# A change to a kernel

A Trainium2 kernel in raw Bass. Each change is traced through the code before it is run; then its result is given, and at the end why.

## The inputs

From the reference program:

~~~python
D_MODEL = 1024
BATCH = 1
SEQ = 512
DEPTH = 1
GRID_W = 64
POOL_WINDOWS = (2, 4, 8, 16)
POOL_WIDTH = D_MODEL // 2
POOL_GROUP = POOL_WIDTH // len(POOL_WINDOWS)
ATTN_HEADS = 8
HEAD_DIM = (D_MODEL // 2) // ATTN_HEADS
ATTN_WIDTH = ATTN_HEADS * HEAD_DIM
MIX_WIDTH = POOL_WIDTH + ATTN_WIDTH
WIN_ROWS_MAX = 8
WIN_COLS = 16
N_EXPERTS = 16
EC_CAPACITY = 2
D_EXPERT = 2 * D_MODEL
PLE_DIM = 256
RMS_EPS = 1e-6
DEPTH_2 = 2
N_A_LAYERS = DEPTH_2 // 2
N_B_LAYERS = DEPTH_2 - N_A_LAYERS
EPS = 1e-6
CHUNK = 128
A_WIDTH = 2 * D_MODEL
A_GROUP_WIDTH = 256
A_GROUPS = A_WIDTH // A_GROUP_WIDTH
HEAD_DIM_2 = 128
DILATED_GROUPS = ((128, 1), (512, 4), (2048, 16))
N_GROUPS = len(DILATED_GROUPS)
Q_HEADS_PER_GROUP = D_MODEL // HEAD_DIM_2
KV_HEADS_PER_GROUP = 2
Q_PER_KV = Q_HEADS_PER_GROUP // KV_HEADS_PER_GROUP
N_Q_HEADS = N_GROUPS * Q_HEADS_PER_GROUP
N_KV_HEADS = N_GROUPS * KV_HEADS_PER_GROUP
B_WIDTH = Q_HEADS_PER_GROUP * HEAD_DIM_2
BAND = 128
def setup_inputs(seed=0):
    out = dict(first_inputs(seed))
    for name, value in second_inputs(seed + 1).items():
        if name != "x":
            out[name + "_2"] = value
    return out
def setup_inputs(seed=0):
    import zlib
    import numpy as np
    out = dict(_drawn_inputs(seed))
    spreads = {}
    factors = {'norm_mix': 4.053,
     'pool_scale': 4.054,
     'q_norm': 8.0,
     'k_norm': 8.0,
     'rpb': 5.334,
     'norm_ffn': 4.328,
     'norm_ple': 8.0,
     'norm_ple_post': 6.953,
     'a_ada_b_2': 8.0,
     'a_norm_g_2': 6.822,
     'a_sgu_g_2': 8.0,
     'a_b_spatial_2': 8.0,
     'kv_ada_b_2': 8.0,
     'kv_norm_g_2': 8.0,
     'k_norm_g_2': 8.0,
     'b_ada_b_2': 8.0,
     'b_norm_g_2': 8.0,
     'b_q_norm_g_2': 8.0}
    for name, (base, spread) in spreads.items():
        noise = np.random.default_rng([zlib.crc32(name.encode()), seed]).standard_normal(out[name].shape)
        drawn = base * np.exp(spread * noise) if base else spread * noise
        out[name] = __import__('jax').numpy.asarray(drawn.astype(out[name].dtype))
    for name, factor in factors.items():
        out[name] = (out[name] * factor).astype(out[name].dtype)
    return out
~~~

## The kernel

This version passes the check below. Parts that the changes do not touch are left out, as marked.

~~~python
from contextlib import ExitStack
import numpy as np
import concourse.bass as bass
from concourse import mybir
P = 128
D = 1024
KD = D // P
S = 512
NT = S // P
HD1, H1 = 64, 8
ROWS, COLS = 8, 64
WIN = 16
NE, CAP, F = 16, 64, 2048
H2, NG, KV2 = 8, 3, 2
EPS = 1e-6
NEG = -1e30
RING = 4
SLAB = 2048
SLABS_E = 24
RING_E = 12
ADDS = 8 * (NE + 1)
F32, F32R, BF16 = mybir.dt.float32, mybir.dt.float32r, mybir.dt.bfloat16
ALU = mybir.AluOpType
ACT = mybir.ActivationFunctionType
AX = mybir.AxisListType
COL_ROWS = (("norm_mix", KD), ("norm_ple", KD), ("a_norm_g_2", KD), ("kv_norm_g_2", KD),
# ... lines 27 to 29 left out
COL = {}
# ... lines 31 to 34 left out
NCOL = _n
# ... lines 36 to 50 left out
    def window(t, kts):
        c = 16 * t + 15 - i // ROWS
        start = np.clip(c - WIN // 2, 0, COLS - WIN)
        kc = (np.concatenate([16 * k + np.arange(16) for k in kts]))
        ok = (kc[None, :] >= start[:, None]) & (kc[None, :] < start[:, None] + WIN)
        return np.repeat(np.where(ok, 0.0, NEG), ROWS, axis=1)
# ... lines 57 to 60 left out
        lo = np.clip(t - w // 2, 0, S - 1)
        hi = np.clip(t + (w - w // 2) - 1, 0, S - 1)
        cnt.append(1.0 / (hi - lo + 1))
    return early, late, wins, np.stack(cnt).astype(np.float32)
def bass_kernel(nc, a, out):
# ... lines 66 to 70 left out
    rpb_wide = nc.dram_tensor("rpb_wide", (ROWS, H1 * ROWS, 63), F32, kind="Internal").ap()
    with ExitStack() as ctx:
        base = (nc.sbuf_base + 31) // 32 * 32
        def at(name, kb, shape, dt=F32):
            return nc.alloc_sbuf_tensor_at(name, shape, dt, offset=base + int(kb * 1024))
        X = at("x_res", 0, [P, NT, D])
        RAW = [at(f"raw{i}", 16 + 8 * i, [P, SLAB]) for i in range(RING)]
        WHI = [at(f"w_hi{i}", 48 + 8 * i, [P, SLAB], F32R) for i in range(2)]
        WLO = [at(f"w_lo{i}", 64 + 8 * i, [P, SLAB], F32R) for i in range(2)]
        AH = at("act_hi", 80, [P, KD, S], F32R)
        AL = at("act_lo", 96, [P, KD, S], F32R)
        BH = at("mix_hi", 112, [P, KD, S], F32R)
        BL = at("mix_lo", 128, [P, KD, S], F32R)
        E_PLACES = (24, 32, 40, 56, 72, 112, 120, 16, 48, 64, 172, 180)
        WE = [at(f"w_expert{i}", kb, [P, SLAB]) for i, kb in enumerate(E_PLACES)]
        _bh, _ah, _q2 = (at(f"x_norm{k}", k, [P, NT, D]) for k in (112, 80, 176))
        XNORM = (_bh, _ah, _bh, _bh, _q2, _q2)
        FULL = [at(f"full{i}", 144 + 2 * i, [P, S]) for i in range(2)]
        SQ = [at(f"square{i}", 148 + 2 * i, [P, S]) for i in range(2)]
        ROWS_IN = at("param_rows", 140, [P, P])
        UP = at("u_padded", 152, [P, 4, S + 16])
# ... lines 92 to 94 left out
        BIAS = at("bias_master", 184.5, [P, H1 * ROWS, 48])
        RPB = at("rpb_padded", 132, [H1, 15, 63])
# ... lines 97 to 101 left out
        DT = at("pool_d", 90, [P, 4, S])
        WP = at("w_pool_sb", 98, [P, 4, P])
        CNT = at("cnt_row", 100, [P, 512])
# ... lines 105 to 108 left out
        XE = at("chosen", 96, [P, KD // 2, P])
        XG = at("gathered_rows", 98, [P, 512])
        HT = at("hidden_t", 100, [P, KD, P])
        GSIL = at("gate_silu", 104, [P, D])
        HR = at("hidden_rows", 108, [P, D])
        Y = at("expert_out", 132, [P, 512])
        SELG = at("sel_gated", 136, [P, NT, P])
        SELT = at("sel_gated_t", 138, [P, S])
        SEL = at("sel", 140, [P, NT, CAP])
        GROW = at("gain_row", 152, [P, D])
        E_ = at("ple_e", 156, [P, NT, D])
        PH = at("p_hi", 172, [P, 2, S], F32R)
        PL = at("p_lo", 176, [P, 2, S], F32R)
        PTOK = at("p_tok", 180, [P, NT, 256])
        WORK = [at(f"topk_work{i}", 184 + 2 * i, [NE, S]) for i in range(2)]
        MASK = at("topk_mask", 188, [NE, S])
        RANK = at("topk_rank", 190, [NE, S])
        WR = at("w_router_sb", 192, [P, KD, NE])
        AFF = at("affinity", 192.5, [P, NT, NE + 1])
        POS = at("position", 193, [P, NT, NE + 1])
        VV = at("v_rows", 152, [P, NT, 2 * D])
        WST = at("w_spatial_t", 184, [P, 8, P])
        WS_IN = at("w_spatial_in", 128, [P, 8, P])
        ACC2 = at("ada_acc2", 188, [P, D])
        GATE_B = at("gate_b", 192, [P, D])
        BS = [at(f"b_spatial{i}", 196 + 0.5 * i, [P, P]) for i in range(2)]
# ... lines 135 to 142 left out
        DG = [at(f"diag{i}", 164 + 6 * i, [P, NG * NT, P]) for i in range(2)]
# ... lines 144 to 147 left out
        GATE_A = at("gate_a", 197, [P, D])
        CE = at("const_early", 201, [P, 3 * P + CAP])
        CL = at("const_late", 202.75, [P, 5 * P])
        CW = at("const_wins", 202.75, [P, 896 + P], BF16)
        PCOL = at("param_cols", 205.25, [P, P])
        ONES = at("ones", 205.75, [P, P])
        ST = at("stats", 206.25, [P, 160])
# ... lines 155 to 157 left out
        def st(i, n=1):
            return ST[:, i:i + n]
        SS, MS, STD, RSTD = st(0, 4), st(4, 4), st(8, 4), st(12, 4)
        QG1, KG1, QG2, KG2 = st(16), st(17), st(18), st(19)
        CSIL, CEXP = st(20, 8), st(28, 8)
        NM = [st(36), st(37)]
        RS = [st(38), st(39)]
        RR = [st(40), st(41)]
        EPSC = st(42)
        ESS, ERSTD = st(44, 4), st(48, 4)
        ADC = {k: st(56 + 8 * i, 8) for i, k in enumerate(("a_add", "a_mul", "kv_add", "kv_mul", "b_add", "b_mul"))}
        ADT = st(104, 8)
        SSV = st(112, 16)
        def pcol(name, k=0, n=1):
            return PCOL[:, COL[name] + k:COL[name] + k + n]
        NORM_MUL = {0: lambda k: pcol("norm_mix", k), 2: lambda k: pcol("norm_ple", k),
                    3: lambda k: ADC["a_mul"][:, k:k + 1], 4: lambda k: ADC["kv_mul"][:, k:k + 1],
                    5: lambda k: ADC["b_mul"][:, k:k + 1]}
        NORM_ADD = {3: lambda k: ADC["a_add"][:, k:k + 1], 4: lambda k: ADC["kv_add"][:, k:k + 1],
                    5: lambda k: ADC["b_add"][:, k:k + 1]}
        def bc(ap, off, n):
            return bass.AP(ap.tensor, ap.offset + off, [[0, P], [1, n]])
        def spread(ap, n):
            return bass.AP(ap.tensor, ap.offset, [list(ap.ap[0]), list(ap.ap[1]), [0, n]])
        def repeat(ap, n):
            return bass.AP(ap.tensor, ap.offset, [list(ap.ap[0]), [0, n], list(ap.ap[1])])
        def ada_done(i):
            return 11 * (i // 4) + 3 * (i % 4) + 2 if i >= 0 else 0
        FOLD0 = 3
        def fold_done(i):
            return 2 * (i - 4 * FOLD0 + 1)
        stream, n_of, before = [], {"W": [], "A": []}, {}
        def slab(kind, src):
            stream.append((src, kind, len(n_of[kind])))
            n_of[kind].append(len(stream) - 1)
            return len(n_of[kind]) - 1
        def fm_src(w, c0):
            return w.rearrange("(k p) n -> p k n", p=P)[:, :, c0:c0 + 256]
        def tm_src(w, k0, c0):
            return w.rearrange("(k p) n -> p k n", p=P)[:, k0:k0 + 4, c0:c0 + 512]
        def wide_src(w, k0, c0):
            return w.rearrange("(k p) n -> p k n", p=P)[:, k0:k0 + 2, c0:c0 + D]
# ... lines 200 to 202 left out
        def ada_slabs(n):
            for _ in range(n):
                if len(n_of["A"]) < len(ada_src):
                    slab("A", ada_src[len(n_of["A"])])
        def tm_slabs(w, k0=0, cols=2, c0=0):
            return [[slab("W", tm_src(w, k0 + 4 * s, c0 + 512 * h)) for s in range(2)] for h in range(cols)]
        w_in, w_a, w_b = a["w_in"][0], a["a_w_in_2"][0], a["b_w_in_2"][0]
        W_IN = []
# ... lines 211 to 213 left out
        W_V = tm_slabs(w_in, 0, 1, 1536)
        W_OUT = tm_slabs(a["w_out"][0], 0, 1)
        ada_slabs(8)
        W_OUT += tm_slabs(a["w_out"][0], 0, 1, 512)
        W_PROJ = slab("W", wide_src(a["w_ple_proj"][0], 0, 0))
        N_E = len(stream)
        W_PGATE = tm_slabs(a["w_ple_gate"][0])
        W_AV = []
# ... lines 222 to 226 left out
        W_AU, W_AZ, W_AO = [], [], []
# ... lines 228 to 236 left out
        W_K = [slab("W", fm_src(a["w_kv_2"], 256 * g)) for g in range(NG)]
        W_VK = [slab("W", fm_src(a["w_kv_2"], 768 + 256 * g)) for g in range(NG)]
        W_Q = [[slab("W", fm_src(w_b, 1024 * g + 256 * i)) for i in range(4)] for g in range(NG)]
        W_Z = [slab("W", fm_src(w_b, 3072 + 256 * i)) for i in range(4)]
        W_BO = tm_slabs(a["b_w_out_2"][0])
        order, fills, count = [], {}, {"act": 0, "dve": 0}
        ring0 = [0]
        def note(key, eng):
            count[eng] += 1
            fills[key] = (len(order), eng, count[eng], ring0[0])
            order.append(key)
        def note_norm(k):
            for kc in range(KD):
                note(("norm", k, kc), "act")
            if k == 1:
                note(("logits",), "dve")
        def note_attn(tag, n):
            for j in range(n + 3):
                if j < n:
                    note((tag + "s", j), "dve")
                if 2 <= j < n + 2:
                    note((tag + "t", j - 2), "act")
                if j >= 3:
                    note((tag + "o", j - 3), "dve")
                if tag == "a1" and j == 12:
                    note(("ada", 1), "dve")
# ... lines 263 to 275 left out
        note(("ada", 2, 0), "dve")
        note(("ada", 2, 1), "dve")
        for g in range(4):
            note(("pool", g), "act")
        for c in range(4):
            note(("ot1", c), "act")
        for h in range(2):
            for t in range(NT):
                note(("wout", h, t), "dve")
        note_norm(1)
        note(("aff_t",), "dve")
        for c in range(2):
            note(("pt", c), "act")
        for h in range(2):
            for t in range(NT):
                note(("proj", h, t), "act")
        note(("pos_t",), "dve")
        N_BEFORE_E, ring0[0] = len(order), len(order)
        COUNT_BEFORE_E = dict(count)
# ... lines 295 to 306 left out
        for g in range(8):
# ... lines 308 to 310 left out
                note(("az", g, c), "act")
            for c in range(2):
                note(("am", g, c), "dve")
            if g in (1, 3):
                note(("ada", 5 + g // 2), "dve")
            if g == 7:
                note(("ada", 7, 0), "dve")
# ... lines 318 to 345 left out
            note(("wg", g), "dve")
        for h in range(H2):
            note(("comb", h), "dve")
            if h + 2 < H2:
                note(("z", h + 2), "act")
        for h in range(2):
            for t in range(NT):
                note(("bo", h, t), "dve")
        def bank(key):
            i, _, _, r0 = fills[key]
            return PS[(i - r0) % 8]
        def fill_no(key):
            return fills[key][0] + 1
        PS = [ctx.enter_context(nc.psum_tensor(f"bank{i}", [P, 512], F32)) for i in range(8)]
        def sem(name):
            return ctx.enter_context(nc.semaphore(name))
# ... lines 362 to 364 left out
        e_loaded = [sem(f"expert_loaded{i}") for i in range(RING_E)]
        place_free = sem("expert_place_free")
        filled = sem("bank_filled")
        freed = {"act": sem("bank_read_by_act"), "dve": sem("bank_read_by_dve")}
        ada_step, ada_fold = sem("ada_step"), sem("ada_folded")
        s_const, s_rows, s_x = sem("consts_loaded"), sem("rows_loaded"), sem("x_loaded")
        s_wins, s_ga, s_wp, s_cnt = sem("windows_loaded"), sem("gate_a_bias"), sem("w_pool_loaded"), sem("counts_loaded")
        s_rpb, s_pad, s_bias = sem("rpb_loaded"), sem("rpb_zeroed"), sem("bias_loaded")
        s_init, s_cols, s_csil, s_cexp = sem("dve_init"), sem("cols_ready"), sem("c_silu"), sem("c_exp")
        n_sq, n_ms, n_sqrt, n_rstd, n_xn = (sem(x) for x in ("norm_sq", "norm_ms", "norm_sqrt", "norm_rstd", "norm_x"))
        f_hi, f_lo = sem("split_hi"), sem("split_lo")
        h_sq, h_rec = sem("head_sq"), sem("head_rec")
        p_step = sem("pool_step")
        a_nm, a_exp, a_rr = sem("neg_max"), sem("exp_done"), sem("row_rec")
# ... lines 379 to 388 left out
        def tm_used(ws, key):
            halves[0] += 1
            used_by[ws[0]] = (half_used, halves[0])
            used_by[ws[1]] = (filled, fill_no(key))
# ... lines 393 to 418 left out
        def slot(n):
            return n % RING
        def down_slab(i):
            return 4 * (i % 2) + i // 2
        def e_last(kb):
            return NE * SLABS_E - RING_E + E_PLACES.index(kb) + 1
        def raw3(n, k):
            return RAW[slot(n)][:, :].rearrange("p (k n) -> p k n", k=k)
        def tile_of(ap, g, t):
            if g == 0:
                return ap[:, t * P:(t + 1) * P]
            return ap.rearrange("p (i r) -> p r i", r=NT)[:, t, :]
        def to_order(ap, g):
            return ap if g == 0 else ap.rearrange("p (i r) -> p r i", r=NT)
        def in_order(ap, g):
            return ap if g == 0 else ap.rearrange("p (r i) -> p r i", r=NT)
        KEYS1 = {0: (0, 1), 1: (0, 1, 2), 2: (1, 2, 3), 3: (2, 3)}
        WINC = {0: 384, 1: 0, 2: 0, 3: 640}
        BJ = {0: 16, 1: 0, 2: 0, 3: 0}
        def item1(j):
            tr, h = ITEMS1[j]
            t = NT - 1 - tr
            kts = KEYS1[t]
            return tr, t, h, kts, len(kts) * P
        def item2(g, j):
            t, h = j // H2, j % H2
            kts = (t - 1, t) if g == 0 and t > 0 else (t,)
            return t, h, kts, len(kts) * P
        slopes = [2.0 ** (-8.0 * (i + 1) / (NG * H2)) for i in range(NG * H2)]
        LGX = at("logits_x", 193.5, [P, NT, NE])
        FSM = at("ffn_small2", 194, [P, 64])
        RMX, RSM, RRC = FSM[:, 0:4], FSM[:, 4:8], FSM[:, 8:12]
        POSC, AFFC, POSN = FSM[:, 12:16], FSM[:, 20:24], FSM[:, 28:32]
        M8 = FSM[0:NE, 32:40]
        ONEROW = bass.AP(ONES.ap().tensor, ONES.ap().offset, [[ONES.ap().ap[0][0], NE], [0, S]])
        V_NORMED, MERGED = 7, 14
        e_sq, v_sq, g_act, x_mul, s_ada, zeroed, g_mul = sem("e_sq"), sem("v_sq"), sem("gmlp_act"), sem("x_mul"), sem("ada_scaled"), sem("zeroed"), sem("gated_values")
        def k2_final(dve, head_final, j):
            g = j // 2
            head_final(("k2", j), ("k2ss", j), 8 + j, pcol("k_norm_g_2"), in_order(K2[:, g, j % 2, :], g),
                       lambda x: to_order(x, g))
        def q2_final(dve, head_final, g, j):
            head_final(("q2", g, j), ("q2ss", g, j), 14 + 8 * g + j, QG2, in_order(Q2[:, j, :], g),
                       lambda x: to_order(x, g))
        block = ctx.enter_context(nc.Block())
        @block.sync
        def _(sp):
# ... lines 466 to 473 left out
            def load(n):
                src, _, _ = stream[n]
                if n >= RING:
                    _, kind, i = stream[n - RING]
                    if kind == "W":
                        sp.wait_ge(lo_ready, i + 1)
                    elif i < 4 * FOLD0:
                        sp.wait_ge(ada_step, ada_done(i))
                    else:
                        sp.wait_ge(ada_fold, fold_done(i))
                sp.dma_start(raw3(n, src.shape[1]), src).then_inc(loaded[slot(n)], 16)
            for n in range(N_E - 1):
                load(n)
                if n == 1:
                    sp.dma_start(CW[:, :], c_wins).then_inc(s_wins, 16)
                    sp.dma_start(GATE_A[:, :], bc(a["a_ada_b_2"], 2 * D, D)).then_inc(s_ga, 16)
            sp.wait_ge(filled, fill_no(("pool", 3)))
            sp.dma_start(GROW[:, :], bc(a["norm_ffn"], 0, D)).then_inc(s_grow, 16)
            sp.dma_start(CL[:, :], c_late).then_inc(s_late, 16)
# ... lines 493 to 497 left out
            def load_expert(e, i, place):
                if i < 16:
                    src = (wg, wu)[i // 8][e, :, i % 8:i % 8 + 1, :]
                else:
                    src = wd[e, down_slab(i - 16)]
                sp.dma_start(WE[place][:, :].rearrange("p (k n) -> p k n", k=1 if i < 16 else 2), src
                             ).then_inc(e_loaded[place], 16)
            for g in range(RING_E):
# ... lines 506 to 508 left out
                if g == 3:
                    sp.wait_ge(filled, fill_no(("wout", 1, 3)))
                if g == 7:
                    sp.wait_ge(lo_ready, W_PROJ + 1)
                if g == 8:
                    sp.wait_ge(filled, fill_no(("proj", 1, 3)))
                if g == 11:
                    sp.wait_ge(k_step, 5 + 16 + 3)
# ... lines 517 to 615 left out
        POOL_STEPS = 1 + 2 + 3 + 4 + 2 * 4
        @block.tensor
        def _(pe):
            mm = nc.tensor.matmul
            at_fill = [0]
            def begin(key):
                assert order[at_fill[0]] == key, (order[at_fill[0]], key)
                at_fill[0] += 1
                i, _, _, r0 = fills[key]
                if i - r0 >= 8:
                    _, eng, n, _ = fills[order[i - 8]]
                    pe.wait_ge(freed[eng], n)
                return bank(key)
# ... lines 629 to 642 left out
            def slab_ready(w):
                pe.wait_ge(lo_ready, w + 1)
                return WHI[w % 2], WLO[w % 2]
            def fm_chunk(w, c, key, ah, al, f0=None):
                hi, lo = slab_ready(w)
                b = begin(key)
                for kc in range(KD):
                    if f0 is not None:
                        pe.wait_ge(f_lo, f0 + kc + 1)
                    cols = slice(kc * 256 + c * P, kc * 256 + (c + 1) * P)
                    mm(b[:, :], hi[:, cols], ah[:, kc, :], start=(kc == 0), stop=False)
                    mm(b[:, :], hi[:, cols], al[:, kc, :], start=False, stop=False)
                    last = mm(b[:, :], lo[:, cols], ah[:, kc, :], start=False, stop=(kc == KD - 1))
                last.then_inc(filled, 1)
# ... lines 657 to 677 left out
            def head_squares(key, j, ones_ap):
                pe.wait_ge(h_sq, j + 1)
                b = begin(key)
                mm(b[:, :], ones_ap, SQ[j % 2][:, :], start=True, stop=True).then_inc(filled, 1)
            def ada_ready(b_):
                if b_ < FOLD0:
                    pe.wait_ge(ada_step, ada_done(4 * b_ + 3))
                else:
                    pe.wait_ge(ada_fold, fold_done(4 * b_ + 3))
            def ada_cols(b_, acc):
                ada_ready(b_)
                b = begin(("ada", b_))
                for c in range(KD):
                    last = mm(b[:, c:c + 1], acc[:, c * P:(c + 1) * P], ONES[:, 0:1], start=True, stop=True)
                last.then_inc(filled, 1)
            def ada_rows(b_, acc):
                ada_ready(b_)
                for h in range(2):
                    b = begin(("ada", b_, h))
                    mm(b[:, :], ONES[:, :], acc[:, h * 512:(h + 1) * 512], start=True, stop=True).then_inc(filled, 1)
# ... lines 698 to 793 left out
            HALF = (slice(0, CAP), slice(CAP, P))
            def gather():
                for t in range(NT):
                    for x in range(2):
                        last = mm(PS[5][HALF[x], :], SEL[:, t, :], XNORM[1][:, t, x * 512:(x + 1) * 512],
                                  start=(t == 0), stop=(t == NT - 1), skip_group_check=True)
                last.then_inc(m_x, 1)
            def turn_chosen():
                for c in range(KD // 2):
                    last = nc.tensor.transpose(PS[6][:, c * P:(c + 1) * P], XG[:, c * P:(c + 1) * P], ident)
                last.then_inc(m_xt, 1)
            def turn_selection():
                for t in range(NT):
                    last = nc.tensor.transpose(PS[7][:, t * P:(t + 1) * P], SELG[:, t, :], ident)
                last.then_inc(m_s, 1)
            def turn_hidden(half):
                for j in range(4):
                    q, k = 2 * half + j // 2, j % 2
                    cols = HR[:, q * 256:(q + 1) * 256].rearrange("p (c k) -> p k c", k=2)[:, k, :]
                    last = nc.tensor.transpose(PS[half][:, j * P:(j + 1) * P], cols, ident)
                last.then_inc(m_h, 1)
            def expert_in(place, k, b0):
                for n in range(2):
                    for x in range(2):
                        r = slice(x * D + n * 512, x * D + (n + 1) * 512)
                        last = mm(PS[b0 + n][HALF[x], :], XE[:, k % 4, HALF[k // 4]], WE[place][:, r],
                                  start=(k == 0), stop=(k == KD - 1), skip_group_check=True)
                last.then_inc(e_used, 1)
            def expert_out(place, i):
                q, half = i // 2, i % 2
                for k in range(2):
                    for x in range(2):
                        r = slice(k * D + x * 512, k * D + (x + 1) * 512)
                        last = mm(PS[4][HALF[x], :], HT[:, 2 * q + k, HALF[half]], WE[place][:, r],
                                  start=(i == 0 and k == 0), stop=(i == 7 and k == 1), skip_group_check=True)
                last.then_inc(e_used, 1)
            def combine(t, base_):
                if t:
                    pe.wait_ge(d_add, base_ + 2 * t)
                for x in range(2):
                    mm(PS[6 + x][:, :], SELT[HALF[x], t * P:(t + 1) * P], Y[HALF[x], :], start=True, stop=True
                       ).then_inc(m_c, 1)
# ... lines 836 to 989 left out
        JUNK = at("junk", 148, [P, D])
        @block.scalar
        def _(act):
            for t in range(NT):
                act.dma_start(X[:, t, :], a["x"][0, t * P:(t + 1) * P, :]).then_inc(s_x, 16)
            split_at, f = [0], [0]
            def split_upto(w_last):
                while split_at[0] <= w_last:
                    w = split_at[0]
                    n = n_of["W"][w]
                    act.wait_ge(loaded[slot(n)], 16 * (n // RING + 1))
                    if w >= 2:
                        act.wait_ge(*used_by[w - 2])
                    nc.scalar.copy(WHI[w % 2][:, :], RAW[slot(n)][:, :]).then_inc(hi_ready, 1)
                    split_at[0] += 1
            def take(key):
                act.wait_ge(filled, fill_no(key))
                return bank(key)
            def stats(k, x_ready):
                for t in range(NT):
                    act.wait_ge(*x_ready(t))
                    nc.scalar.activation(XNORM[k][:, t, :], X[:, t, :], ACT.Square, accum_out=SS[:, t:t + 1]
                                         ).then_inc(n_sq, 1)
                    act.wait_ge(n_ms, 4 * k + t + 1)
                    nc.scalar.activation(STD[:, t:t + 1], MS[:, t:t + 1], ACT.Sqrt).then_inc(n_sqrt, 1)
            def full(key, out_ap=None, in_ap=None, mul=1.0, add=0.0):
                b = take(key)
                if f[0] >= 2:
                    act.wait_ge(f_lo, f[0] - 1)
                dst = FULL[f[0] % 2][:, :]
                nc.scalar.activation(dst if out_ap is None else out_ap(dst), b[:, :] if in_ap is None else in_ap(b[:, :]),
                                     ACT.Identity, bias=add, scale=mul).then_inc(freed["act"], 1)
                f[0] += 1
            def norm_full(k):
                for kc in range(KD):
                    full(("norm", k, kc), mul=NORM_MUL[k](kc), add=NORM_ADD[k](kc) if k in NORM_ADD else 0.0)
            def head_square(key, j):
                nc.scalar.activation(SQ[j % 2][:, :], take(key)[:, :], ACT.Square).then_inc(h_sq, 1)
            def head_std(key, j, width, reader=None):
                b = take(key)
                if reader is not None:
                    act.wait_ge(freed["dve"], fills[reader][2])
                nc.scalar.activation(FULL[j % 2][:, :], b[:, :], ACT.Sqrt, bias=EPSC, scale=1.0 / width
                                     ).then_inc(freed["act"], 1)
            def attention(tag, n_items, j0, s_buf, p_buf, pt_buf, width, nm, rs):
                for j in range(n_items + 2):
                    if j >= 2:
                        n = width(j - 2)
                        b = take((tag + "t", j - 2))
                        if j >= 4:
                            act.wait_ge(filled, fill_no((tag + "o", j - 4)))
                        nc.scalar.copy(pt_buf[j % 2][:, 0:n], b[:, 0:n]).then_inc(freed["act"], 1)
                    if j < n_items:
                        n = width(j)
                        act.wait_ge(a_nm, j0 + j + 1)
                        if j >= 2:
                            act.wait_ge(filled, fill_no((tag + "t", j - 2)))
                            if tag == "a1":
                                act.wait_ge(a_rr, j - 1)
                        nc.scalar.activation(p_buf[j % 2][:, 0:n], s_buf[j % 2][:, 0:n], ACT.Exp, bias=nm(j),
                                             accum_out=rs(j)).then_inc(a_exp, 1)
            stats(0, lambda t: (s_x, 64))
            act.wait_ge(s_init, 4)
            split_upto(0)
            act.wait_ge(freed["dve"], 1)
            nc.scalar.activation(CSIL, pcol("c_2", 0, KD), ACT.Silu).then_inc(s_csil, 1)
            norm_full(0)
            split_upto(1)
            for j in range(12):
                if j % 2 == 0:
                    split_upto(W_IN[j // 2] + 1)
                if j < 4:
                    b = take(("in", j))
                    nc.scalar.copy(UP[:, j, 8:8 + S].rearrange("p (r c) -> p c r", r=ROWS),
                                   b[:, :].rearrange("p (c r) -> p c r", r=ROWS)).then_inc(freed["act"], 1)
                else:
                    head_square(("in", j), j - 4)
# ... lines 1067 to 1072 left out
            split_upto(W_OUT[0][1])
            attention("a1", len(ITEMS1), 0, S1, P1, PT1, lambda j: item1(j)[4], lambda j: NM[j % 2], lambda j: RS[j % 2])
            for g in range(4):
                full(("pool", g), mul=pcol("pool_scale", g))
            for c in range(4):
                full(("ot1", c), out_ap=lambda x: x.rearrange("p (r c) -> p c r", r=ROWS),
                     in_ap=lambda x: x[:, ::-1].rearrange("p (c r) -> p c r", r=ROWS))
            for h in range(2):
                split_upto(W_OUT[h][1] + 1)
            stats(1, lambda t: (freed["dve"], fills[("wout", 1, t)][2]))
# ... lines 1083 to 1088 left out
            nc.scalar.activation(LGX[:, :, :], LGX[:, :, :], ACT.Exp).then_inc(k_exp, 1)
            act.wait_ge(r_used, KD)
            for c in range(2):
                full(("pt", c))
            for h in range(2):
                for t in range(NT):
                    nc.scalar.copy(E_[:, t, h * 512:(h + 1) * 512], take(("proj", h, t))[:, :]).then_inc(freed["act"], 1)
# ... lines 1096 to 1103 left out
            def rows_in(n):
                act.wait_ge(m_x, n)
                nc.scalar.copy(XG[:, :], PS[5][:, :]).then_inc(v_xg, 1)
            def chosen_out(n):
                act.wait_ge(m_xt, n)
                nc.scalar.copy(XE[:, :, :], PS[6][:, :].rearrange("p (c j) -> p c j", c=KD // 2)).then_inc(v_xe, 1)
# ... lines 1110 to 1126 left out
            stats(2, lambda t: (d_add, 8 * NE + 2 * t + 2))
            act.wait_ge(k_step, 25)
            nc.scalar.activation(ERSTD, ESS, ACT.Sqrt).then_inc(k_exp, 1)
            norm_full(2)
            for h in range(2):
                split_upto(W_PGATE[h][1] + 1)
                for t in range(NT):
# ... lines 1134 to 1211 left out
        def _(dve):
# ... lines 1213 to 1230 left out
            def split_upto(w_last):
                while split_at[0] <= w_last:
                    w = split_at[0]
                    while len(folded) < len(ada_src) and n_of["A"][len(folded)] < n_of["W"][w]:
                        fold(len(folded))
                    dve.wait_ge(hi_ready, w + 1)
                    tt(WLO[w % 2][:, :], RAW[slot(n_of["W"][w])][:, :], WHI[w % 2][:, :].bitcast(F32),
                       ALU.subtract).then_inc(lo_ready, 1)
                    split_at[0] += 1
            def take(key):
                dve.wait_ge(filled, fill_no(key))
                return bank(key)
            def norm_tile(k, t):
# ... lines 1244 to 1249 left out
                if k == 1:
                    if t == 0:
                        dve.wait_ge(s_grow, 16)
                    stt(out=XNORM[k][:, t, :], in0=X[:, t, :], scalar=RSTD[:, one], in1=GROW[:, :],
                        op0=ALU.mult, op1=ALU.mult).then_inc(n_xn, 1)
                else:
                    ts(XNORM[k][:, t, :], X[:, t, :], RSTD[:, one], None, ALU.mult).then_inc(n_xn, 1)
            def norm_behind(k, t):
                if t:
                    norm_tile(k, t - 1)
                if t == NT - 1:
                    norm_tile(k, t)
            def split_full(hi, lo, sem_, value, view=None):
                src = FULL[f[0] % 2][:, :]
                if view is not None:
                    src = view(src)
                dve.wait_ge(sem_, value)
                nc.vector.tensor_copy(hi, src).then_inc(f_hi, 1)
                dve.wait_ge(f_hi, f[0] + 1)
                tt(lo, src, hi.bitcast(F32), ALU.subtract).then_inc(f_lo, 1)
                f[0] += 1
            def norm_split(k, perm=False):
                for kc in range(KD):
                    hi, lo = AH[:, kc, :], AL[:, kc, :]
                    if perm:
                        hi, lo = (x.rearrange("p (c r) -> p r c", r=ROWS) for x in (hi, lo))
                    split_full(hi, lo, freed["act"], fills[("norm", k, kc)][2],
                               (lambda x: x.rearrange("p (r c) -> p r c", r=ROWS)) if perm else None)
            def head_final(key, sskey, j, gain, out_ap, view=lambda x: x):
                r = FULL[j % 2][:, :]
                dve.wait_ge(freed["act"], fills[sskey][2])
                nc.vector.reciprocal(r, r).then_inc(h_rec, 1)
                dve.wait_ge(h_rec, j + 1)
                stt(out=out_ap, in0=view(bank(key)[:, :]), scalar=gain, in1=view(r), op0=ALU.mult, op1=ALU.mult
                    ).then_inc(freed["dve"], 1)
            ADA = {0: ("a_add", "a_ada_b_2", None), 1: ("a_mul", "a_ada_b_2", "a_norm_g_2"),
                   3: ("kv_add", "kv_ada_b_2", None), 4: ("kv_mul", "kv_ada_b_2", "kv_norm_g_2"),
                   5: ("b_add", "b_ada_b_2", None), 6: ("b_mul", "b_ada_b_2", "b_norm_g_2")}
            def ada_out(b_):
                dst, bias, gain = ADA[b_]
                b = take(("ada", b_))
                if gain is None:
                    tt(ADC[dst], b[:, 0:KD], pcol(bias, 0, KD), ALU.add).then_inc(freed["dve"], 1)
                else:
                    tt(ADT, b[:, 0:KD], pcol(bias, KD, KD), ALU.add).then_inc(freed["dve"], 1)
                    dve.wait_ge(freed["dve"], fills[("ada", b_)][2])
                    stt(out=ADC[dst], in0=ADT, scalar=1.0, in1=pcol(gain, 0, KD), op0=ALU.add, op1=ALU.mult
                        ).then_inc(s_ada, 1)
            def ada_gate(b_, gate, s_bias_):
                dve.wait_ge(s_bias_, 16)
                for h in range(2):
                    b = take(("ada", b_, h))
                    part = gate[:, h * 512:(h + 1) * 512]
                    tt(part, b[:, :], part, ALU.add).then_inc(freed["dve"], 1)
            def gated_out(keys, gate, norm=None):
                for key in keys:
                    h, t = key[-2:]
# ... lines 1307 to 1309 left out
                    if i >= 2:
                        dve.wait_ge(x_upd, 8 + i - 1)
                    tt(SQ[i % 2][:, :], b[:, :], gate[:, h * 512:(h + 1) * 512], ALU.mult).then_inc(freed["dve"], 1)
                    dve.wait_ge(freed["dve"], fills[key][2])
                    part = X[:, t, h * 512:(h + 1) * 512]
                    tt(part, part, SQ[i % 2][:, :], ALU.add).then_inc(x_upd, 1)
                    if norm is not None:
                        norm_behind(norm, t)
# ... lines 1318 to 1325 left out
            dve.wait_ge(freed["dve"], 1)
            ts(QG1, pcol("q_norm"), HD1 ** -0.5, None, ALU.mult).then_inc(s_cols, 1)
            ts(QG2, pcol("b_q_norm_g_2"), P ** -0.5, None, ALU.mult).then_inc(s_cols, 1)
            split_upto(0)
            norm_split(0, perm=True)
            split_upto(1)
            dve.wait_ge(s_cols, 2)
            def in_final(j):
                q = j < 8
                out_ap = Q1[:, j - 4, ::-1] if q else K1[:, j - 8, :]
                head_final(("in", j), ("inss", j), j - 4, QG1 if q else pcol("k_norm"), out_ap)
# ... lines 1337 to 1348 left out
            for j in range(n_items + 3):
                if j < n_items:
# ... lines 1351 to 1355 left out
                    tt(S1[j % 2][:, 0:n].rearrange("p (j k) -> p j k", k=ROWS),
                       b[:, 0:n].rearrange("p (j k) -> p j k", k=ROWS), bias, ALU.add).then_inc(freed["dve"], 1)
                    dve.wait_ge(freed["dve"], fills[("a1s", j)][2])
                    nc.vector.tensor_reduce(NM[j % 2], S1[j % 2][:, 0:n], AX.X, ALU.max, negate=True).then_inc(a_nm, 1)
                if 2 <= j < n_items + 2:
                    dve.wait_ge(a_exp, j - 1)
# ... lines 1362 to 1371 left out
                    ada_out(1)
            ada_gate(2, GATE_A, s_ga)
            for g in range(4):
                split_full(BH[:, g, :], BL[:, g, :], freed["act"], fills[("pool", g)][2])
            dve.wait_ge(filled, fill_no(("ot1", 3)))
            for c in range(4):
                split_full(BH[:, 4 + c, :], BL[:, 4 + c, :], freed["act"], fills[("ot1", c)][2])
            for h in range(2):
                split_upto(W_OUT[h][1] + 1)
                for t in range(NT):
                    part = X[:, t, h * 512:(h + 1) * 512]
                    tt(part, part, take(("wout", h, t))[:, :], ALU.add).then_inc(freed["dve"], 1)
                    if h == 1:
                        norm_behind(1, t)
# ... lines 1386 to 1390 left out
            dve.wait_ge(k_step, 2)
            tt(LGX[:, :, :], lg, spread(RMX, NE), ALU.subtract).then_inc(freed["dve"], 1)
            dve.wait_ge(k_exp, 1)
            nc.vector.tensor_reduce(RSM, LGX[:, :, :], AX.X, ALU.add).then_inc(k_step, 1)
            dve.wait_ge(k_step, 3)
            nc.vector.reciprocal(RRC, RSM).then_inc(k_step, 1)
            dve.wait_ge(k_step, 4)
            tt(AFF[:, :, 0:NE], LGX[:, :, :], spread(RRC, NE), ALU.mult).then_inc(k_step, 1)
            nc.vector.tensor_copy(WORK[0][:, :], take(("aff_t",))[0:NE, :]).then_inc(freed["dve"], 1)
            for c in range(2):
                split_full(PH[:, c, :], PL[:, c, :], freed["act"], fills[("pt", c)][2])
            split_upto(W_PROJ)
            dve.wait_ge(freed["dve"], fills[("aff_t",)][2])
            n = 5
# ... lines 1405 to 1414 left out
            dve.wait_ge(k_step, n + 2)
            tt(RANK[:, :], WORK[1][:, :], MASK[:, :], ALU.mult).then_inc(k_step, 1)
            nc.vector.tensor_copy(POS[:, :, 0:NE], take(("pos_t",))[:, 0:NT * NE].rearrange("p (t e) -> p t e", e=NE)
                                  ).then_inc(freed["dve"], 1)
            dve.wait_ge(freed["dve"], fills[("pos_t",)][2])
            def select_inputs(pos):
                for t in range(NT):
                    last = ts(SEL[:, t, :], jmod[:, 0:CAP], pos[:, t:t + 1], None, ALU.is_equal)
                last.then_inc(d_sel, 1)
# ... lines 1424 to 1428 left out
            def add_combined(j, base_):
                t, h = j // 2, j % 2
                dve.wait_ge(m_c, base_ + (j + 1))
                part = X[:, t, h * 512:(h + 1) * 512]
                tt(part, part, PS[6 + j % 2][:, :], ALU.add).then_inc(d_add, 1)
            dve.sem_inc(d_selg, 1)
            with dve.Fori(0, NE) as e:
# ... lines 1436 to 1450 left out
                for h in range(2):
                    dve.wait_ge(v_silu, e * 2 + (h + 1))
                    r = slice(h * 512, (h + 1) * 512)
                    tt(HR[:, r], GSIL[:, r], PS[2 + h][:, :], ALU.mult).then_inc(d_hid, 1)
            split_upto(W_PGATE[0][1])
            for j in range(8):
# ... lines 1457 to 1460 left out
            ts(ESS, ESS, 1.0 / D, EPS, ALU.mult, ALU.add).then_inc(k_step, 1)
            dve.wait_ge(k_exp, 2)
            nc.vector.reciprocal(ERSTD, ERSTD).then_inc(k_step, 1)
            norm_split(2)
            dve.wait_ge(k_step, 26)
            dve.wait_ge(s_grow, 32)
            for t in range(NT):
                stt(out=E_[:, t, :], in0=E_[:, t, :], scalar=ERSTD[:, t:t + 1], in1=GROW[:, :],
                    op0=ALU.mult, op1=ALU.mult).then_inc(k_step, 1)
            for h in range(2):
                split_upto(W_PGATE[h][1] + 1)
                for t in range(NT):
# ... lines 1473 to 1475 left out
                    r = slice(h * 512, (h + 1) * 512)
                    tt(SQ[i % 2][:, :], SQ[i % 2][:, :], E_[:, t, r], ALU.mult).then_inc(x_mul, 1)
                    dve.wait_ge(x_mul, i + 1)
                    tt(X[:, t, r], X[:, t, r], SQ[i % 2][:, :], ALU.add).then_inc(x_upd, 1)
                    if h == 1:
                        norm_behind(3, t)
# ... lines 1482 to 1595 left out
            def diagonals(h):
                for g in range(NG):
                    for t in range(NT):
                        ts(DG[h % 2][:, g * NT + t, :], ident, NM2[:, g, t * H2 + h:t * H2 + h + 1], None,
                           ALU.mult).then_inc(c_step, 1)
# ... lines 1601 to 1616 left out
_OUTS = [((1, S, D), "float32")]
def kernel(**inputs):
# ... lines 1619 to 1624 left out
    for name in inputs:
        x = _np.ascontiguousarray(inputs[name])
        arrays[f"in_{name}"] = x
        args[name] = nc.dram_tensor(f"in_{name}", x.shape, _mybir.dt.from_np(x.dtype), kind="ExternalInput").ap()
    shape, dtype = _OUTS[0]
    out = nc.dram_tensor("out_0", shape, _mybir.dt.from_np(_np.dtype(dtype)), kind="ExternalOutput").ap()
# ... lines 1631 to 1634 left out
~~~

## The check

Each version is built for the chip and then run in the instruction-level simulator with its race detector on. The run must end, and the outputs must be finite and agree with the reference within bounds. A version can fail by a data race, a semaphore race, a deadlock, NaN or inf, wrong values, a read of memory that it has not written, or a refusal by the build. The simulator fills memory that was never written with NaN and refuses most reads of bytes that still belong to an earlier tile. The race detector takes semaphore waits and drains, with what follows from them, as order. Queue order serves between TensorE's matmuls and transposes, except in the row-tile case below; on another engine it does not order a compute instruction's write after an earlier compute instruction's read, whatever the distance. It also counts as data races, when nothing orders them, two engines on one PSUM bank and 32-partition quadrant, reads included; two matmuls from different row tiles of one tiling mode into one bank and quadrant; and two Pool instructions in which different Q7 cores both read or both write the same 16 partitions, the cores being counted from each operand's start partition. A wait on an engine's compute instruction covers its earlier compute instructions. Most reads of SBUF or PSUM bytes last written under another tensor's name are refused, padding included.

## Change 1, to the kernel above

~~~diff
--- before.py
+++ after.py
@@ -239,7 +239,7 @@
         W_Q = [[slab("W", fm_src(w_b, 1024 * g + 256 * i)) for i in range(4)] for g in range(NG)]
         W_Z = [slab("W", fm_src(w_b, 3072 + 256 * i)) for i in range(4)]
         W_BO = tm_slabs(a["b_w_out_2"][0])
-        order, fills, count = [], {}, {"act": 0, "dve": 0}
+        order, fills, count = [], {}, {"act": 0, "dve": 0, "lo": 0}
         ring0 = [0]
         def note(key, eng):
             count[eng] += 1
@@ -247,7 +247,8 @@
             order.append(key)
         def note_norm(k):
             for kc in range(KD):
-                note(("norm", k, kc), "act")
+                note(("norm", k, kc), "lo" if k in (0, 2) else "act")
+                count["lo"] += k in (3, 4, 5)
             if k == 1:
                 note(("logits",), "dve")
         def note_attn(tag, n):
@@ -276,16 +277,16 @@
         note(("ada", 2, 0), "dve")
         note(("ada", 2, 1), "dve")
         for g in range(4):
-            note(("pool", g), "act")
+            note(("pool", g), "lo")
         for c in range(4):
-            note(("ot1", c), "act")
+            note(("ot1", c), "lo")
         for h in range(2):
             for t in range(NT):
                 note(("wout", h, t), "dve")
         note_norm(1)
         note(("aff_t",), "dve")
         for c in range(2):
-            note(("pt", c), "act")
+            note(("pt", c), "lo")
         for h in range(2):
             for t in range(NT):
                 note(("proj", h, t), "act")
@@ -311,6 +312,7 @@
                 note(("az", g, c), "act")
             for c in range(2):
                 note(("am", g, c), "dve")
+                count["lo"] += 1
             if g in (1, 3):
                 note(("ada", 5 + g // 2), "dve")
             if g == 7:
@@ -346,6 +348,7 @@
             note(("wg", g), "dve")
         for h in range(H2):
             note(("comb", h), "dve")
+            count["lo"] += 1
             if h + 2 < H2:
                 note(("z", h + 2), "act")
         for h in range(2):
@@ -365,14 +368,15 @@
         e_loaded = [sem(f"expert_loaded{i}") for i in range(RING_E)]
         place_free = sem("expert_place_free")
         filled = sem("bank_filled")
-        freed = {"act": sem("bank_read_by_act"), "dve": sem("bank_read_by_dve")}
+        f_hi, f_lo = sem("split_hi"), sem("split_lo")
+        freed = {"act": sem("bank_read_by_act"), "dve": sem("bank_read_by_dve"), "lo": f_lo}
         ada_step, ada_fold = sem("ada_step"), sem("ada_folded")
         s_const, s_rows, s_x = sem("consts_loaded"), sem("rows_loaded"), sem("x_loaded")
+        s_xg = [sem(f"x_grid_loaded{t}") for t in range(NT)]
         s_wins, s_ga, s_wp, s_cnt = sem("windows_loaded"), sem("gate_a_bias"), sem("w_pool_loaded"), sem("counts_loaded")
         s_rpb, s_pad, s_bias = sem("rpb_loaded"), sem("rpb_zeroed"), sem("bias_loaded")
         s_init, s_cols, s_csil, s_cexp = sem("dve_init"), sem("cols_ready"), sem("c_silu"), sem("c_exp")
         n_sq, n_ms, n_sqrt, n_rstd, n_xn = (sem(x) for x in ("norm_sq", "norm_ms", "norm_sqrt", "norm_rstd", "norm_x"))
-        f_hi, f_lo = sem("split_hi"), sem("split_lo")
         h_sq, h_rec = sem("head_sq"), sem("head_rec")
         p_step = sem("pool_step")
         a_nm, a_exp, a_rr = sem("neg_max"), sem("exp_done"), sem("row_rec")
@@ -428,6 +432,8 @@
             if g == 0:
                 return ap[:, t * P:(t + 1) * P]
             return ap.rearrange("p (i r) -> p r i", r=NT)[:, t, :]
+        def from_grid(ap):
+            return ap[:, ::-1].rearrange("p (c r) -> p c r", r=ROWS)
         def to_order(ap, g):
             return ap if g == 0 else ap.rearrange("p (i r) -> p r i", r=NT)
         def in_order(ap, g):
@@ -484,6 +490,10 @@
                 sp.dma_start(raw3(n, src.shape[1]), src).then_inc(loaded[slot(n)], 16)
             for n in range(N_E - 1):
                 load(n)
+                if n == 3:
+                    sp.wait_ge(n_xn, NT)
+                    for t in range(NT):
+                        sp.dma_start(X[:, t, :], a["x"][0, t * P:(t + 1) * P, :]).then_inc(s_x, 16)
                 if n == 1:
                     sp.dma_start(CW[:, :], c_wins).then_inc(s_wins, 16)
                     sp.dma_start(GATE_A[:, :], bc(a["a_ada_b_2"], 2 * D, D)).then_inc(s_ga, 16)
@@ -991,7 +1001,8 @@
         @block.scalar
         def _(act):
             for t in range(NT):
-                act.dma_start(X[:, t, :], a["x"][0, t * P:(t + 1) * P, :]).then_inc(s_x, 16)
+                grid = bass.AP(a["x"].tensor, a["x"].offset + t * P // ROWS * D, [[D, P // ROWS], [S // ROWS * D, ROWS], [1, D]])
+                act.dma_start(X[:, t, :], grid).then_inc(s_xg[t], 16)
             split_at, f = [0], [0]
             def split_upto(w_last):
                 while split_at[0] <= w_last:
@@ -1020,6 +1031,14 @@
                 nc.scalar.activation(dst if out_ap is None else out_ap(dst), b[:, :] if in_ap is None else in_ap(b[:, :]),
                                      ACT.Identity, bias=add, scale=mul).then_inc(freed["act"], 1)
                 f[0] += 1
+            def split_hi(key, dst, in_ap=None, mul=1.0):
+                b = take(key)
+                nc.scalar.activation(dst, b[:, :] if in_ap is None else in_ap(b[:, :]), ACT.Identity, scale=mul
+                                     ).then_inc(f_hi, 1)
+                f[0] += 1
+            def norm_hi(k):
+                for kc in range(KD):
+                    split_hi(("norm", k, kc), AH[:, kc, :], mul=NORM_MUL[k](kc))
             def norm_full(k):
                 for kc in range(KD):
                     full(("norm", k, kc), mul=NORM_MUL[k](kc), add=NORM_ADD[k](kc) if k in NORM_ADD else 0.0)
@@ -1048,12 +1067,12 @@
                                 act.wait_ge(a_rr, j - 1)
                         nc.scalar.activation(p_buf[j % 2][:, 0:n], s_buf[j % 2][:, 0:n], ACT.Exp, bias=nm(j),
                                              accum_out=rs(j)).then_inc(a_exp, 1)
-            stats(0, lambda t: (s_x, 64))
+            stats(0, lambda t: (s_xg[t], 16))
             act.wait_ge(s_init, 4)
             split_upto(0)
             act.wait_ge(freed["dve"], 1)
             nc.scalar.activation(CSIL, pcol("c_2", 0, KD), ACT.Silu).then_inc(s_csil, 1)
-            norm_full(0)
+            norm_hi(0)
             split_upto(1)
             for j in range(12):
                 if j % 2 == 0:
@@ -1073,10 +1092,9 @@
             split_upto(W_OUT[0][1])
             attention("a1", len(ITEMS1), 0, S1, P1, PT1, lambda j: item1(j)[4], lambda j: NM[j % 2], lambda j: RS[j % 2])
             for g in range(4):
-                full(("pool", g), mul=pcol("pool_scale", g))
+                split_hi(("pool", g), BH[:, g, :], mul=pcol("pool_scale", g))
             for c in range(4):
-                full(("ot1", c), out_ap=lambda x: x.rearrange("p (r c) -> p c r", r=ROWS),
-                     in_ap=lambda x: x[:, ::-1].rearrange("p (c r) -> p c r", r=ROWS))
+                split_hi(("ot1", c), BH[:, 4 + c, :].rearrange("p (r c) -> p c r", r=ROWS), in_ap=from_grid)
             for h in range(2):
                 split_upto(W_OUT[h][1] + 1)
             stats(1, lambda t: (freed["dve"], fills[("wout", 1, t)][2]))
@@ -1089,7 +1107,7 @@
             nc.scalar.activation(LGX[:, :, :], LGX[:, :, :], ACT.Exp).then_inc(k_exp, 1)
             act.wait_ge(r_used, KD)
             for c in range(2):
-                full(("pt", c))
+                split_hi(("pt", c), PH[:, c, :])
             for h in range(2):
                 for t in range(NT):
                     nc.scalar.copy(E_[:, t, h * 512:(h + 1) * 512], take(("proj", h, t))[:, :]).then_inc(freed["act"], 1)
@@ -1127,7 +1145,7 @@
             stats(2, lambda t: (d_add, 8 * NE + 2 * t + 2))
             act.wait_ge(k_step, 25)
             nc.scalar.activation(ERSTD, ESS, ACT.Sqrt).then_inc(k_exp, 1)
-            norm_full(2)
+            norm_hi(2)
             for h in range(2):
                 split_upto(W_PGATE[h][1] + 1)
                 for t in range(NT):
@@ -1268,13 +1286,18 @@
                 dve.wait_ge(f_hi, f[0] + 1)
                 tt(lo, src, hi.bitcast(F32), ALU.subtract).then_inc(f_lo, 1)
                 f[0] += 1
-            def norm_split(k, perm=False):
+            def split_lo(key, hi, lo, view=lambda x: x, mul=1.0):
+                assert fills[key][2] == f[0] + 1, key
+                dve.wait_ge(f_hi, f[0] + 1)
+                stt(out=view(lo), in0=bank(key)[:, :], scalar=mul, in1=view(hi.bitcast(F32)), op0=ALU.mult,
+                    op1=ALU.subtract).then_inc(f_lo, 1)
+                f[0] += 1
+            def norm_lo(k):
                 for kc in range(KD):
-                    hi, lo = AH[:, kc, :], AL[:, kc, :]
-                    if perm:
-                        hi, lo = (x.rearrange("p (c r) -> p r c", r=ROWS) for x in (hi, lo))
-                    split_full(hi, lo, freed["act"], fills[("norm", k, kc)][2],
-                               (lambda x: x.rearrange("p (r c) -> p r c", r=ROWS)) if perm else None)
+                    split_lo(("norm", k, kc), AH[:, kc, :], AL[:, kc, :], mul=NORM_MUL[k](kc))
+            def norm_split(k):
+                for kc in range(KD):
+                    split_full(AH[:, kc, :], AL[:, kc, :], freed["act"], fills[("norm", k, kc)][2])
             def head_final(key, sskey, j, gain, out_ap, view=lambda x: x):
                 r = FULL[j % 2][:, :]
                 dve.wait_ge(freed["act"], fills[sskey][2])
@@ -1327,7 +1350,7 @@
             ts(QG1, pcol("q_norm"), HD1 ** -0.5, None, ALU.mult).then_inc(s_cols, 1)
             ts(QG2, pcol("b_q_norm_g_2"), P ** -0.5, None, ALU.mult).then_inc(s_cols, 1)
             split_upto(0)
-            norm_split(0, perm=True)
+            norm_lo(0)
             split_upto(1)
             dve.wait_ge(s_cols, 2)
             def in_final(j):
@@ -1372,10 +1395,14 @@
                     ada_out(1)
             ada_gate(2, GATE_A, s_ga)
             for g in range(4):
-                split_full(BH[:, g, :], BL[:, g, :], freed["act"], fills[("pool", g)][2])
-            dve.wait_ge(filled, fill_no(("ot1", 3)))
+                split_lo(("pool", g), BH[:, g, :], BL[:, g, :], mul=pcol("pool_scale", g))
             for c in range(4):
-                split_full(BH[:, 4 + c, :], BL[:, 4 + c, :], freed["act"], fills[("ot1", c)][2])
+                assert fills[("ot1", c)][2] == f[0] + 1
+                dve.wait_ge(f_hi, f[0] + 1)
+                hi, lo = (x[:, 4 + c, :].rearrange("p (r c) -> p c r", r=ROWS) for x in (BH, BL))
+                tt(lo, from_grid(bank(("ot1", c))[:, :]), hi.bitcast(F32), ALU.subtract).then_inc(f_lo, 1)
+                f[0] += 1
+            dve.wait_ge(s_x, 16 * NT)
             for h in range(2):
                 split_upto(W_OUT[h][1] + 1)
                 for t in range(NT):
@@ -1398,7 +1425,7 @@
             tt(AFF[:, :, 0:NE], LGX[:, :, :], spread(RRC, NE), ALU.mult).then_inc(k_step, 1)
             nc.vector.tensor_copy(WORK[0][:, :], take(("aff_t",))[0:NE, :]).then_inc(freed["dve"], 1)
             for c in range(2):
-                split_full(PH[:, c, :], PL[:, c, :], freed["act"], fills[("pt", c)][2])
+                split_lo(("pt", c), PH[:, c, :], PL[:, c, :])
             split_upto(W_PROJ)
             dve.wait_ge(freed["dve"], fills[("aff_t",)][2])
             n = 5
@@ -1461,7 +1488,7 @@
             ts(ESS, ESS, 1.0 / D, EPS, ALU.mult, ALU.add).then_inc(k_step, 1)
             dve.wait_ge(k_exp, 2)
             nc.vector.reciprocal(ERSTD, ERSTD).then_inc(k_step, 1)
-            norm_split(2)
+            norm_lo(2)
             dve.wait_ge(k_step, 26)
             dve.wait_ge(s_grow, 32)
             for t in range(NT):
~~~

### Trace

1. The hunks in order.
- `count` gains "lo". The keys norm 0, norm 2, pool, ot1 and pt become "lo". `count["lo"]` also advances for norms 3 to 5, am and comb.
- `freed["lo"]` is `f_lo`, and four semaphores `s_xg` are new.
- `from_grid` is a new view.
- SP reloads X at n == 3 on `s_x`. ACT's first X load is in grid order on `s_xg[t]`.
- ACT gets `split_hi` and `norm_hi`, writing AH, BH and PH directly. DVE gets `split_lo` and `norm_lo`, reading PSUM and writing AL, BL and PL.
- The ot1 path on DVE loses `dve.wait_ge(filled, fill_no(("ot1", 3)))` and gains a wait on `s_x`.

2. Do the "lo" counts match the increments of `f_lo`? Norm 0 gives 1 to 8, pool 9 to 12, ot1 13 to 16, pt 17 and 18, norm 2 19 to 26. On DVE `f[0]` is 0 at norm 0, 8 at pool 0, 12 at ot1 0, 16 at pt 0 and 18 at norm 2, so `assert fills[key][2] == f[0] + 1` holds at each. Norm 1 adds nothing to "lo". Its ACT code is partly left out, but it stays on "act". Norm 3 begins at 26 with `split_full`. The counts agree.

3. Can different increments meet a wait on `f_hi`? ACT increments it for splits 1 to 26, and DVE does so from 27. DVE's split 26 waits for `f_hi` 26 before DVE reaches its own 27th increment, so both are ordered. `f_lo` is incremented by DVE only.

4. Do ACT and DVE collide on a PSUM bank? For norm 0, kc = 0, ACT reads after `filled` and increments `f_hi` to 1; DVE waits for 1 and reads the same bank, then sets `f_lo` to 1. The bank's next fill waits for `freed["lo"]` at 1, which also covers the ACT read. kc = 7 repeats this with 8. The Trainium skill's PSUM page makes concurrent reads by two engines on one bank and quadrant a collision; `dve.wait_ge(f_hi, f[0] + 1)` excludes it.

5. Are the operands legal and the values equal? `stt` takes one PSUM tensor, one SBUF tensor and a [P, 1] scalar. It computes bank*gain - hi, and ACT wrote hi as F32R from the same product. In pt the scalar is 1.0. In ot1 both engines use `from_grid` over the bank, and the (c r) view of BH and BL matches it. All are fine.

6. Does the grid load give the old AH order? The pattern is `[[D, 16], [64*D, 8], [1, D]]` at offset 16*t*D, so partition 8c + r holds token 64r + 16t + c. Transposed, column 128t + 8c + r is the (c r) order that `perm=True` formerly produced. t = 0 starts at token 0 and t = 3 at token 48; the last is 7*64 + 48 + 15 = 511. In bounds. The destination is [128, 1024] against a source shape of [16, 8, 1024], with equal element counts and row order. Whether the builder wants equal shapes is not shown.

7. Is the reload of X ordered? SP waits for `n_xn` at 4. Each norm tile follows its Square through mean and sqrt, so the ACT and DVE reads of X are finished. Loads 0 to 3 have been issued, and the printed norm 0 path needs no later slab, so no cycle appears. DVE waits `s_x` at 64 before the first wout addition. All four DMAs increment `s_x`, and 64 needs all of them complete. Closed.

8. AH, PH and FULL. Norm 0 is AH's first use. At norm 2, AH lies over XNORM[1] (80 to 96), read by PE in gather before the norm 2 transposes, so `take` covers it. PH (172 to 176) follows PE's earlier work in the queue. FULL is no longer used by these splits; its next `full` use is at norm 3 with `f_lo` at 25 or more. `act.wait_ge(r_used, KD)` remains. Closed.

9. BH and BL for pool. ACT writes BH[:, g] (112 to 120) after the pool g fill, and DVE writes BL[:, g] (128 to 136) after `f_hi`. The attention matmuls precede pool on PE. The passing code made DVE wait for nothing more here, so the ot1 source does not have to lie in these two ranges.

10. BH and BL for ot1. What did the removed wait protect? In the old loop DVE read FULL and wrote BH[:, 4 + c] (120 to 128) and BL[:, 4 + c] (136 to 144). For c = 0 it already waited for ACT's copy, hence for fill ot1 0. The added wait for ot1 3 ordered every ot1 transpose before the first such write. DVE touched no ot1 bank there, and later wout reads have their own `take`. So the only printed effect of that line is on the 16 KiB being written. It is needed if the token-major attention rows read by the four transposes share 120 to 128 or 136 to 144. Their address is in left-out lines, so this is an inference.

11. Trace that case now. PE fills ot1 0, 1, 2, 3 in turn, with no wait on ACT's new writes between them beyond bank reuse eight fills back. ACT takes ot1 0 when `filled` reaches it and writes BH[:, 4] at 120 to 122. DVE waits only for `f_hi` 13 and writes BL[:, 4] at 136 to 138. Transposes 1 to 3 may still be reading their columns from all rows. Does any other wait close it? ACT has only `take(key)`, DVE has only `f_hi`, and `dve.wait_ge(s_x, 16 * NT)` comes after the loop. Nothing printed orders these writes behind ot1 1 to 3. The overlap faults whether the source is in the BH half (ACT's write) or the BL half (DVE's write). At c = 3 the write is safe; at c = 0, 1 and 2 it is not.

12. Weighing. Counts, banks, grid order and reload close. The one protection removed is the wait for the last ot1 transpose, and no new line replaces it for either writer. Its specific target points to a real overlap, although the address is unseen. The forecast is a data race between PE's reads of the attention rows in ot1 1 to 3 and ACT's or DVE's early writes into the upper halves of BH and BL. Should the rows lie elsewhere, the version passes, and the riskiest new access is the X reload, closed by `sp.wait_ge(n_xn, NT)`.

Verdict before the run: it fails with a data race (chance of passing: 31 in 100).

### Result

The version failed with a data race.

~~~text
RaceCondition: Single-core race (core 0)
WRITE(mix_hi_60) without proper synchronization with prior op READ(o1_102) which is PE instruction #676, but this WRITE is only synchronized with PE instructions through #675.
Prior Instruction I-1720 :  PE Matmult wait:S[bank_read_by_dve]>=75 out=[dt.float32@bank2_set:[[512, 128], [1, 128]]] in=[dt.float32@const_early_155_set:[[448, 128], [1, 128]], dt.float32@o1_102_set+128:[[2048, 128], [1, 128]]] start_tensor_calc=True stop_tensor_calc=True is_transpose=True tile_size=(128, 128) tile_position=(0, 0) 
Current Instruction I-7494 : ACT Activation wait:S[bank_filled]>=138 out=[dt.float32r@mix_hi_60_set+2048:[[4096, 128], [1, 64], [64, 8]]] in=[dt.float32@bank1_set+511:[[512, 128], [-1, 512]], 0, 1, 0] func=ActivationFunctionType.Identity  update:S[split_hi]++1
~~~

## Trying a fix

Step 11 found this fault. ACT's `mix_hi_60` write at +2048 is `BH[:, 4, :]`; it waits only for `bank_filled` 138, thus PE #675, while #676 still reads `o1_102`. ACT needs the removed wait; DVE's BL writes then follow through `f_hi`.

~~~diff
--- before.py
+++ after.py
@@ -1094,4 +1094,5 @@
             for g in range(4):
                 split_hi(("pool", g), BH[:, g, :], mul=pcol("pool_scale", g))
+            act.wait_ge(filled, fill_no(("ot1", 3)))
             for c in range(4):
                 split_hi(("ot1", c), BH[:, 4 + c, :].rearrange("p (r c) -> p c r", r=ROWS), in_ap=from_grid)
~~~

All four transposes finish before ACT's first write to BH's upper half, and `f_hi` carries that order to DVE. The four fills reuse banks that were filled before the pool fills, so none waits for an ot1 split and no cycle arises. The counts are unchanged. The remaining risk is a second fault, hidden so far, in the pt or norm 2 splits, where ACT now writes PH and AH; the printed waits there appear sufficient. Chance of passing: 82 in 100.

The patched version passed the check.

The run confirms, in the simulator only and not on a chip, that the wait cures the fault and that the rest of change 1 passes. It gives up the overlap of ACT's early ot1 splits with the later ot1 fills. The forecast's "All four transposes" means the four fills: the message shows one transpose writing 128 columns, while a fill's bank holds 512. No second place to mend shows.

## Why change 1 failed

A fill's count orders PE work only up to that fill; later fills may still read their source. That comes from the message and the code. Before the change, DVE's wait for the last ot1 fill stood ahead of every ot1 write to the upper half of BH; in change 1 ACT makes those writes with no wait for the later ot1 fills. The Trainium skill's architecture page calls unsynchronised access to the same memory a real hazard, so a chip could transpose overwritten rows (not run).

The trace in hindsight. The forecast was right, and steps 10 and 11 decided it. Step 10 inferred from the removed wait, the address being in left-out lines, that o1 overlaps one of two ranges; the message settles that it overlaps `mix_hi`. The message gives o1 a row of 2048 fp32 elements, which is 8 KiB; since it overlaps `BH[:, 4, :]` at 120 to 122, it cannot reach the half of BL at 136 to 144.

The patched version keeps the X reload and the new bank accesses, which supports steps 4 and 7. Steps 8 and 9 lean partly on left-out attention and PE lines; that version's pass bears them out for the checker only.

To carry over. When a write is moved to another engine, check every wait the old writer held before it, and that the new write is ordered, by its own wait or through others, after every earlier read of whatever shares those bytes, and not only after the fill that it reads.
